# A change to a kernel

A Trainium2 kernel in raw Bass for eight cores. Each change is traced through the code before it is run; then its result is given, and at the end why.

## The inputs

From the reference program:

~~~python
D_MODEL = 1024
BATCH = 1
SEQ = 512
DEPTH = 2
D_MIX = D_MODEL
GLA_HEADS = 4
GLA_DK = 64
GLA_DV = 128
GLA_WIDTH = GLA_HEADS * GLA_DV
GLA_KEY_WIDTH = GLA_HEADS * GLA_DK
GLA_GATE_RANK = 16
GLA_GATE_TEMP = 16.0
GLA_CHUNK = 64
MLA_HEADS = 4
MLA_NOPE = 128
MLA_ROPE = 64
MLA_QK = MLA_NOPE + MLA_ROPE
MLA_DV = 128
MLA_WIDTH = MLA_HEADS * MLA_DV
MLA_Q_RANK = 256
MLA_KV_RANK = 128
ROPE_THETA = 10000.0
Q_BLOCK = 128
EPS = 1e-6
IN_SPLITS = (GLA_KEY_WIDTH, GLA_KEY_WIDTH, GLA_WIDTH, GLA_GATE_RANK, GLA_WIDTH,
             MLA_Q_RANK, MLA_KV_RANK, MLA_ROPE, MLA_WIDTH)
D_IN = sum(IN_SPLITS)
DEPTH_2 = 1
HEAD_DIM = 64
DIL_GROUPS = ((128, 1), (512, 4), (2048, 16))
N_GROUPS = 3
HEADS_PER_GROUP = 4
N_ATTN_HEADS = N_GROUPS * HEADS_PER_GROUP
ATTN_W = N_ATTN_HEADS * HEAD_DIM
ATTN_OUT_W = HEADS_PER_GROUP * HEAD_DIM
BLK = 128
SGU_CHUNK = 128
SGU_GROUPS = 4
SGU_W = 512
SGU_GROUP_W = SGU_W // SGU_GROUPS
N_BRANCH = 2
MEM_LEN = 256
MEM_HEADS = 4
def setup_inputs(seed=0):
    out = dict(first_inputs(seed))
    for name, value in second_inputs(seed + 1).items():
        if name != "x":
            out[name + "_2"] = value
    return out
def setup_inputs(seed=0):
    import zlib
    import numpy as np
    out = dict(_drawn_inputs(seed))
    spreads = {}
    factors = {'b_gla_gate': 8.0,
     'gla_norm_g': 4.099,
     'mla_q_norm_g': 8.0,
     'mla_kv_norm_g': 8.0,
     'q_head_g': 8.0,
     'k_head_g': 8.0,
     'g_mix_2': 6.139,
     'b_gate_2': 3.853,
     'g_sgu_2': 8.0,
     'g_cross_2': 8.0,
     'g_mem_2': 8.0,
     'g_ffn_2': 11.857}
    for name, (base, spread) in spreads.items():
        noise = np.random.default_rng([zlib.crc32(name.encode()), seed]).standard_normal(out[name].shape)
        drawn = base * np.exp(spread * noise) if base else spread * noise
        out[name] = __import__('jax').numpy.asarray(drawn.astype(out[name].dtype))
    for name, factor in factors.items():
        out[name] = (out[name] * factor).astype(out[name].dtype)
    return out
~~~

## The kernel

This version passes the check below. Parts that the changes do not touch are left out, as marked.

~~~python
from contextlib import ExitStack
import numpy as np
import concourse.bass as bass
from concourse import mybir
ALU = mybir.AluOpType
ACT = mybir.ActivationFunctionType
F32 = mybir.dt.float32
F32R = mybir.dt.float32r
I32 = mybir.dt.int32
U32 = mybir.dt.uint32
AX_X = mybir.AxisListType.X
N_CORES = 8
P = 128
S = 512
D = 1024
T = S // P
DK = D // P
KB = 1024
EPS = 1e-6
NEG = -3.0e38
PAD_SCORE = -1.0e30
DEPTH = 2
GH, GDK, GDV, GCH = 4, 64, 128, 64
NCH = S // GCH
MH, NOPE, ROPE, MDV = 4, 128, 64, 128
QK = NOPE + ROPE
QR_RANK, KV_RANK = 256, 128
COL_QK, COL_V, COL_LR, COL_GG, COL_C, COL_MG = 0, 512, 1024, 1040, 1552, 2000
# ... lines 29 to 34 stand in the diff
OWN_ROWS = slice(P - OWN, P)
HALVES = (slice(0, OWN), OWN_ROWS)
DIRECT = ('q2', 'u', 'g', 'bs', 'ba', 'wo2', 'qc', 'oc', 'gu', 'dn')
AW = 768
SGW = 512
# ... lines 40 to 46 stand in the diff
FFW = 256
FFN = FF // FFW
STAGES = 4
HRING = 6
RRING = 3
# ... lines 52 to 57 left out
EARLY_SLOTS = 4
RING_SLOTS = 12
OWN_RING = 4
# ... lines 61 to 63 left out
LOOK = 4
LOOK_DVE = 3
LOOK_DVE_OWN = 4
# ... lines 67 to 91 left out
def weight_units():
    units, blocks = [], {}
    def stream(key, pieces, row0, k_tiles, n, per=2):
        ids = []
        for k0 in range(0, k_tiles, per):
# ... lines 97 to 99 left out
        blocks[key] = ids
# ... lines 101 to 110 left out
        for part_, r in (("wog", 0), ("wom", 512)):
# ... lines 112 to 133 left out
    for part_ in range(1, 3):
# ... lines 135 to 153 left out
        self.known, self.value = known, {}
        self.marks, self.readers, self.bank, self.units = {}, {}, {}, {}
# ... lines 156 to 161 left out
        self.counts, self.sems, self.engine = counts, sems, engine
        self.seen, self.last = {}, (None, 0)
    def wait_ge(self, sem, value):
        if value > self.seen.get(id(sem), 0):
            self.engine.wait_ge(sem, value)
            self.seen[id(sem)] = value
    def mark(self, sem, *key, frees=None, by=1):
        name, value = self.counts.add(sem, (sem,) + key, by)
        self.last = (self.sems[name], value)
        if frees is not None:
            self.counts.readers.setdefault(frees, []).append(self.counts.marks[(sem,) + key])
        return by
    def raises(self, key, frees=None):
        return self.sems[key[0]], self.mark(*key, frees=frees)
def program(nc, ctx, known, a, out):
    c = Counts(known)
    sems = {name: ctx.enter_context(nc.semaphore(name)) for name in SEMAPHORES}
    def done(*key):
        if known is None:
            return None, 0
        name, value = known.marks[key]
        return sems[name], value
    def at(*key):
        return done(*key)[1]
    def sb(name, shape, dt=F32):
        return ctx.enter_context(nc.sbuf_tensor(name, shape, dt))
    ident = sb("ident", [P, P])
# ... lines 189 to 211 left out
    def place(name, shape, at, dt=F32):
# ... lines 213 to 220 left out
    a_hl = place("a_hl", [P, 2, DK, S], A_AT, F32R)
    a_hi, a_lo = a_hl[:, 0], a_hl[:, 1]
    xn = place("xn", [P, T, D], 0)
# ... lines 224 to 304 left out
    SS, RS, RV, RT = 0, 32, 64, 128
    DEN, NMX, RD = 160, 200, 240
    MX2, LSE, AL, SUM2, SLOPE, HEAD_SHIFT = 280, 300, 320, 340, 350, 360
    MEM_SS, MEM_RS, SV_SS, SV_RS, OWN_SS, OWN_RS, OWN_REST = 370, 374, 378, 380, 382, 384, 386
# ... lines 309 to 323 left out
        ps = ps[:, (k % 2) * 2 * P:(k % 2 + 1) * 2 * P]
# ... lines 325 to 348 left out
    units, blocks = weight_units()
    n_units = len(units)
# ... lines 351 to 377 left out
    EARLY = FIRST + 1
    slot_sem.append(IN_FFN)
    slot_sem += [LAST + s for s in range(EARLY_SLOTS)]
    slot_sem[IN_FFN + 1] = TEMP + 1
    IN_RINGS = EARLY + EARLY_SLOTS
# ... lines 383 to 391 left out
    joins = {0: [(s, None, n_units) for s in range(RRING)]
# ... lines 393 to 411 left out
        joins[u_] = [tuple(joining)]
# ... lines 413 to 415 left out
    first_ffn = blocks[("gu", 0)][0][0]
    joins[first_ffn + JOIN_C] = [(s, ("psum_ready", "vc", 2, 1), n_units) for s in
                                 [LAST + half_ + s_ for s_ in range(half_)] + [IN_RINGS + s_ for s_ in range(2 * (HRING - OWN_RING), RING_SLOTS)]]
    for u_, *joining in (
            (first_ffn + JOIN_A, TEMP, ("psum_ready", "bs", 1), n_units),
            (first_ffn + JOIN_A + 1, TEMP + 2, ("psum_ready", "wo2", 1), n_units),
            (first_ffn + JOIN_B, IN_FFN, ("psum_ready", "cs"), n_units),
            (first_ffn + JOIN_B + 1, IN_FFN + 3, ("psum_ready", "cpT"), n_units),
# ... lines 424 to 430 stand in the diff
        slot, event, last_unit = free.pop(0)
        slot_of.append(slot)
        freed_by.append(event)
        free.append((slot, ("w_used" if u in direct else "w_split", u), last_unit))
    def slot_semaphore(n):
        return f"w_raw{n}" if n < FIRST + RING_SLOTS - T else f"load_x{n - (FIRST + RING_SLOTS - T)}"
    def raw_view(u):
        kk, n, _ = units[u]
# ... lines 439 to 447 left out
    for i, (_, name, n) in enumerate(GAINS):
# ... lines 449 to 452 left out
    def gain(name, k):
        return gains[:, row[name] + k:row[name] + k + 1]
    def gains_of(name, n, k=0):
        return gains[:, row[name] + k:row[name] + k + n].unsqueeze(2).to_broadcast([P, n, OWN])
    def own_tiles(ps, n=4):
# ... lines 458 to 464 left out
    def _(engine):
        pe = Engine(c, sems, engine)
        holder, count, done_units, ring = [None] * 8, [0], [0], list(range(8))
        def take(key):
            b = ring[count[0] % len(ring)]
            count[0] += 1
            if holder[b] is not None:
                for reader in (known.readers[holder[b]] if known else []):
                    pe.wait_ge(sems[reader[0]], reader[1])
            holder[b] = key
            c.bank[key] = b
            return psum[:, b, :]
        def skip(n):
            count[0] += n
        def ready(key):
            c.units[key] = done_units[0]
            return pe.mark("psum_ready", *key)
        def transposes(key, pieces, dst_n=P):
            ps = take(key)
            for j, (src, off) in enumerate(pieces):
                n_part, n_free = src.shape[0], src.shape[1]
# ... lines 486 to 492 stand in the diff
            k = 0
            for u, kk in blocks[key]:
                pe.wait_ge(*done("w_split", u))
                wh, wl = (unit_view(r, u, kk, n) for r in (w_hi, w_lo))
                for j in range(kk):
                    if x_key is not None:
                        pe.wait_ge(*done(*x_key, k0 + k))
                    for m in outs:
                        if m not in banks:
                            banks[m] = take(key + (m,))
                        if mode == "tok":
                            xh, xl = sel(hi[:, k0 + k, :], m), sel(lo[:, k0 + k, :], m)
                            pairs = [(xh, wh[:, j, :]), (xh, wl[:, j, :]), (xl, wh[:, j, :])]
                            ps = banks[m][:, 0:n]
                        else:
                            f = slice(m * P, min((m + 1) * P, n))
                            if m in needed:
                                xh, xl = needed_columns(hi[:, k0 + k, :]), needed_columns(lo[:, k0 + k, :])
                            else:
                                xh, xl = hi[:, k0 + k, cols], lo[:, k0 + k, cols]
                            pairs = [(wh[:, j, f], xh), (wh[:, j, f], xl), (wl[:, j, f], xh)]
                            ps = banks[m][0:f.stop - f.start, 0:cols.stop - cols.start]
                            if m in needed:
                                ps = by_six(banks[m][0:f.stop - f.start, :])
                        for i, (lhs, rhs) in enumerate(pairs):
                            ins = nc.tensor.matmul(ps, lhs, rhs, start=(first and k == 0 and i == 0),
                                                   stop=(final and k == total - 1 and i == 2))
                        last = k == total - 1
                        if last and m == outs[-1]:
                            done_units[0] += 1
                        if last:
                            ins.then_inc(sems["psum_ready"], ready(key + (m,)))
                    k += 1
                if k < total:
# ... lines 527 to 534 stand in the diff
                    total = sum(kk for _, kk in blocks[key])
                    k = 0
                    for u, kk in blocks[key]:
                        pe.wait_ge(*done("w_split", u))
                        wh, wl = (unit_view(r, u, kk, 512) for r in (w_hi, w_lo))
                        for j in range(kk):
                            if x_key is not None:
                                pe.wait_ge(*done(*x_key, k0 + k))
                            xh, xl = (x_tile(s_[:, k0 + k, :], t) for s_ in (hi, lo))
                            nc.tensor.matmul(ps, xh, wh[:, j, :], start=(k == 0), stop=False)
# ... lines 545 to 571 stand in the diff
                for k in range(DK):
                    by_vector = l == 0 and t < T - 1
                    if (t == T - 1 or by_vector) and k == 0:
                        pe.wait_ge(sems["xn"], at("xn", nm, t))
                    if k == (0 if t < T - 1 else DK // 2) and not by_vector:
                        pe.wait_ge(sems["xn_act"], at("xn_act", nm, t))
                    if len(banks) <= k // 2:
# ... lines 579 to 581 left out
                    if t % 2 == 1 and k % 2 == 1:
                        ins.then_inc(sems["psum_ready"], ready(("hT", nm, half_, k // 2)))
        def product_by_halves(key, l, n, hi, lo, sel, turned_behind):
            for half_ in range(2):
                banks, k = {}, 0
                for i, (u, kk) in enumerate(blocks[key]):
                    pe.wait_ge(*done("w_split", u))
                    wh, wl = (unit_view(r, u, kk, n) for r in (w_hi, w_lo))
                    for j in range(kk):
                        pe.wait_ge(*done("x_split", ("norm", l), half_, k))
                        for m in (2 * half_, 2 * half_ + 1):
# ... lines 593 to 599 left out
                            if k == DK - 1:
                                if m == T - 1:
                                    done_units[0] += 1
                                ins.then_inc(sems["psum_ready"], ready(key + (m,)))
# ... lines 604 to 611 left out
        pe.wait_ge(sems["const"], at("const", "ident"))
        pe.wait_ge(sems["load_gains"], at("load_gains"))
        transposes(("gains",), [(g_rows[0:NROW, :], 0)])
        for l in range(DEPTH):
            nm = ("norm", l)
            t0 = FIRST_TILE[l]
            if l == 0:
                half_transposes(l, 0)
            sel, needed = (token_tile, ()) if l == 0 else (mixed_tile, range(4))
# ... lines 621 to 630 left out
                ins.then_inc(sems["psum_ready"], ready(("logit", l, m)))
# ... lines 632 to 650 left out
                                ins.then_inc(sems["psum_ready"], ready(("gs", l, tp, par)))
# ... lines 652 to 664 left out
                    ins.then_inc(sems["psum_ready"], ready(("gu", l, tp, cc)))
# ... lines 666 to 679 left out
                                    ins.then_inc(sems["psum_ready"], ready(("go", l, tp, par)))
# ... lines 681 to 695 left out
                                        ins.then_inc(sems["psum_ready"], ready(("go", l, tp, par)))
# ... lines 697 to 740 left out
            def mla_scores(h):
                pe.wait_ge(sems["qkT"], at("qkT", l, "qr", h // 2))
                r = HALVES[h % 2]
                for tiles in (range(t0, 2), range(2, T)) if h == 0 else (range(t0, T),):
# ... lines 745 to 747 left out
                    for i, ps, n, tok in sums:
                        ins = nc.tensor.matmul(ps[:, 0:n], q_rt[r, h // 2, tok], k_rt[r, h // 2, 0:n],
                                               start=False, stop=True)
                        ins.then_inc(sems["psum_ready"], ready(("s", l, h, i)))
            def mla_turn(h):
                for i in range(t0, T):
                    pe.wait_ge(*done("probs", l, h, i))
# ... lines 755 to 757 left out
            def mla_out(h):
# ... lines 759 to 763 left out
                for j in range(T):
                    pe.wait_ge(*done("probs_t", l, h, j))
# ... lines 766 to 768 left out
                ins.then_inc(sems["psum_ready"], ready(("pv", l, h)))
            mla_scores(0)
            for h in range(MH):
                if h + 1 < MH:
                    mla_scores(h + 1)
                else:
                    between(T - 1, 6, 1)
                mla_turn(h)
# ... lines 777 to 788 stand in the diff
            total = sum(kk for _, kk in blocks[key])
            k = 0
            for u, kk in blocks[key]:
                pe.wait_ge(*done("w_raw", u))
                raw = raw_view(u).rearrange("p (k n) -> p k n", k=kk)
                for j in range(kk):
                    pe.wait_ge(*done(*wait(k)))
# ... lines 796 to 802 left out
            ins.then_inc(sems["psum_ready"], ready(key))
            c.marks[("w_used", u)] = c.marks[("psum_ready",) + key]
        def turn(key, parts, by=fold):
            ps = take(("T",) + key)
            m = 0
            for part_, n in parts:
                pe.wait_ge(*done("staged", *part_))
# ... lines 810 to 813 left out
            ins.then_inc(sems["psum_ready"], ready(("T",) + key))
        def own_transposes(nm, b):
            ps = take(("hT", nm, b))
            pe.wait_ge(sems["own_x"], at("own_x", nm, b))
            for k in range(DK // 2):
                at_ = (b * DK // 2 + k) * P
                ins = nc.tensor.transpose(ps[:, k * OWN:(k + 1) * OWN], x[OWN_ROWS, T - 1, at_:at_ + P],
                                          ident[OWN_ROWS, OWN_ROWS])
            ins.then_inc(sems["psum_ready"], ready(("hT", nm, b)))
        def own_mix(k):
# ... lines 824 to 834 stand in the diff
        for g in (1, 2, 0):
            ps = take(("ds", g))
            for pr in range(2):
                pe.wait_ge(sems["k2_copied"], at("k2_copied", 2 * g + pr))
                for hh in range(2):
                    r = slice(64 * hh, 64 * hh + 64)
                    ins = nc.tensor.matmul(ps[r, pr * KEYS:(pr + 1) * KEYS], q2[r, 2 * g + pr, :],
                                           k2[r, 2 * g + pr, :], start=True, stop=True)
            ins.then_inc(sems["psum_ready"], ready(("ds", g)))
        product(("v2n",), "tok", range(1, 3), 256, a_hi, a_lo)
        own_product(("u",), own_mix, mix_ready)
        pe.wait_ge(sems["mix_split"], at("mix_split", "run"))
# ... lines 847 to 849 left out
        ps = take(("wsT",))
        for g in range(4):
            ins = nc.tensor.transpose(ps[:, g * OWN:(g + 1) * OWN], ws[:, g, :], ident[0:OWN, 0:OWN])
        ins.then_inc(sems["psum_ready"], ready(("wsT",)))
        for b in range(4):
# ... lines 855 to 857 left out
            if b == 1:
# ... lines 859 to 864 left out
                ins.then_inc(sems["psum_ready"], ready(("mix",)))
# ... lines 866 to 875 left out
        ps = take(("dv",))
# ... lines 877 to 879 left out
        for g in range(3):
            pe.wait_ge(*done("pt2", g))
# ... lines 882 to 891 left out
        ins.then_inc(sems["psum_ready"], ready(("dv",)))
# ... lines 893 to 913 left out
        ps = take(("cs",))
# ... lines 915 to 918 left out
        ins.then_inc(sems["psum_ready"], ready(("cs",)))
# ... lines 920 to 926 left out
        ps = take(("cpv",))
# ... lines 928 to 933 left out
        ins.then_inc(sems["psum_ready"], ready(("cpv",)))
# ... lines 935 to 963 left out
    def _(engine):
        act = Engine(c, sems, engine)
        rounded, look_ahead = [0], [LOOK]
        def round_until(n):
            while rounded[0] < min(n, n_units):
                u = rounded[0]
                rounded[0] += 1
                if u in direct:
                    continue
                kk, n_, _ = units[u]
                act.wait_ge(*done("w_raw", u))
                if ring_before(u) is not None:
                    act.wait_ge(*done("w_used", ring_before(u)))
                nc.scalar.activation(w_hi[:, ring_row(u), 0:kk * n_], raw_view(u),
                    ACT.Copy).then_inc(sems["w_hi"], act.mark("w_hi", u))
        def bank_of(*key, look=None):
            if known is not None:
                round_until(known.units[key] + (look or look_ahead[0]))
# ... lines 982 to 988 stand in the diff
            nc.scalar.activation(xn[:, t, first:D], x[:, t, first:D], ACT.Copy,
                scale=st[:, RS + t:RS + t + 1]).then_inc(sems["xn_act"], act.mark("xn_act", nm, t))
        def square_half(nm, t):
            act.wait_ge(*done("x_half", nm))
            nc.scalar.activation(xn[:, t, 0:D // 2], x[:, t, 0:D // 2], ACT.Square,
                accum_out=st[:, HALF:HALF + 1]).then_inc(sems["half_squares"], act.mark("half_squares", nm))
        def square_tile(nm, t, begin=0):
            act.wait_ge(*done("x", nm, t))
# ... lines 997 to 1004 stand in the diff
                if t == tiles[0]:
# ... lines 1006 to 1011 stand in the diff
                ps = bank_of("hT", nm, half_, k // 2, look=look)
                if l > 0 and half_ == 0 and k >= GH:
# ... lines 1014 to 1024 stand in the diff
            n_q = (T - t0) * P
            first_units = [u for u, _ in blocks[("c", l)]]
            if l == 0:
                square_tile(nm, 0)
                square_tile(nm, 1)
                round_until(first_units[0] + 1)
                square_tile(nm, 2)
# ... lines 1032 to 1049 left out
            for t in range(T):
                ps = bank_of("c", l, t)
                if t == 0 and l > 0:
                    act.wait_ge(sems["y_split"], at("y_split", 0, 7))
                nc.scalar.activation(cbuf[:, t, :], ps[:, 0:C_W + RANK], ACT.Copy).then_inc(sems["c_copied"],
                    act.mark("c_copied", l, t, frees=("c", l, t)))
            for t in range(T):
                ps = bank_of("v", l, t)
                nc.scalar.activation(v_g[:, t, :], ps, ACT.Copy).then_inc(sems["v_copied"], act.mark("v_copied", l,
# ... lines 1059 to 1064 left out
            nc.scalar.activation(lr_t[:, :], ps[0:RANK, :], ACT.Copy).then_inc(sems["lr_copied"],
                act.mark("lr_copied", l, frees=("lrT", l)))
            for m in range(4):
                ps = bank_of("qk", l, m)
                if l == 0 or m >= 2:
                    nc.scalar.activation(whole(qk_t[:, m, :], l), whole(ps, l, True), ACT.Copy).then_inc(sems["qk_copied"],
                        act.mark("qk_copied", l, m, frees=("qk", l, m)))
                else:
                    for dst, src in needed_pieces(qk_t[:, m, :], ps):
                        nc.scalar.activation(dst, src, ACT.Copy).then_inc(sems["qk_copied"], act.mark("qk_copied", l,
# ... lines 1075 to 1099 left out
                    act.wait_ge(sems["psum_ready"], at("psum_ready", "s", l - 1, MH - 1, T - 1))
# ... lines 1101 to 1167 left out
            turned = ([("kn", h, k_nt) for h in range(MH)] + [("kr", m, k_rt) for m in range(2)]
                      + [("qn", 0, q_nt), ("qn", 1, q_nt), ("qr", 0, q_rt), ("qn", 2, q_nt), ("qn", 3, q_nt),
                         ("qr", 1, q_rt)])
            for what, h, dst in turned:
# ... lines 1172 to 1174 left out
                scale = gain((what[0] + "_head_g", l), 0) if what[1] == "n" else 1.0
                n_tok = S if what[0] == "k" else n_q
                nc.scalar.activation(dst[:, h, 0:n_tok], ps[:, 0:n_tok], ACT.Copy, scale=scale).then_inc(sems["qkT"],
# ... lines 1178 to 1188 left out
            def turn(h, j):
                ps = bank_of("pT", l, h, j)
                seen = slice((max(j, t0) - t0) * P, n_q)
                nc.scalar.activation(probs_t[:, j, seen], ps[:, seen],
                    ACT.Copy).then_inc(sems["probs_t"], act.mark("probs_t", l, h, j, frees=("pT", l, h, j)))
            def normalise_last(h):
                col = RD + h * T + T - 1
                act.wait_ge(sems["one_over"], at("one_over", l, h, T - 1))
                nc.scalar.activation(probs[:, h % 2, T - 1, :], probs[:, h % 2, T - 1, :], ACT.Copy,
                    scale=st[:, col:col + 1]).then_inc(sems["probs_act"], act.mark("probs_act", l, h, T - 1))
# ... lines 1199 to 1201 left out
            for h in range(MH):
# ... lines 1203 to 1211 left out
                nc.scalar.activation(a_hi[:, GH + h, :], ytmp[:, h % 2, :], ACT.Copy).then_inc(sems["y_hi"],
# ... lines 1213 to 1215 left out
        def round_past(key, look):
            if known is not None:
                round_until(known.units[key] + look)
        def own_squares(nm, look):
            round_past(*look)
            act.wait_ge(sems["own_x"], at("own_x", nm, 1))
            nc.scalar.activation(own_sq[OWN_ROWS, :], x[OWN_ROWS, T - 1, :], ACT.Square,
                accum_out=st[OWN_ROWS, OWN_SS:OWN_SS + 1]).then_inc(sems["own_squares"], act.mark("own_squares", nm))
        def own_norm(nm, look):
# ... lines 1225 to 1232 stand in the diff
        for m in range(4):
            ps = bank_of("k2p", m)
            nc.scalar.activation(k2[:, 2 + m, :], ps[:, 0:KEYS], ACT.Copy).then_inc(sems["k2_copied"],
                act.mark("k2_copied", 2 + m, frees=("k2p", m)))
        for m in range(2):
            ps = bank_of("k2n", m)
            nc.scalar.activation(k2[:, m, :], ps[:, 0:KEYS], ACT.Copy).then_inc(sems["k2_copied"],
                act.mark("k2_copied", m, frees=("k2n", m)))
        ps = bank_of("T", "q2")
        nc.scalar.activation(q2[:, :, :], own_tiles(ps, 6), ACT.Copy, scale=0.125).then_inc(sems["q2_copied"],
            act.mark("q2_copied", frees=("T", "q2")))
        for t in range(2):
            ps = bank_of("v2p", t)
            nc.scalar.activation(v2[:, t, 256:AW], ps, ACT.Copy).then_inc(sems["v2_copied"],
# ... lines 1247 to 1263 left out
        for t in (1, 2):
            ps = bank_of("v2n", t)
            nc.scalar.activation(v2[:, t - 1, 0:256], ps[:, 0:256], ACT.Copy).then_inc(sems["v2_copied"],
                act.mark("v2_copied", "n", t, frees=("v2n", t)))
        ps = bank_of("sv", 0)
        nc.scalar.activation(sv[:, :], ps, ACT.Gelu_apprx_tanh).then_inc(sems["sv_gelu"],
            act.mark("sv_gelu", frees=("sv", 0)))
        ps = bank_of("T", "u")
        nc.scalar.activation(u_t[:, :, :], own_tiles(ps), ACT.Gelu_apprx_tanh).then_inc(sems["u_gelu"],
            act.mark("u_gelu", frees=("T", "u")))
        ps = bank_of("wsT")
        nc.scalar.activation(w_st[:, :, :], own_tiles(ps), ACT.Copy).then_inc(sems["wst_copied"],
# ... lines 1276 to 1289 left out
        for kp in range(4):
            ps = bank_of("mT", kp)
            for k in (2 * kp, 2 * kp + 1):
                nc.scalar.activation(m_hl[:, 0, k, :], ps[:, k % 2 * 256:k % 2 * 256 + 256], ACT.Copy,
                    scale=gain("mem", k)).then_inc(sems["m_hi"], act.mark("m_hi", k))
        ps = bank_of("dv")
# ... lines 1296 to 1304 left out
        ps = bank_of("T", "qc")
        nc.scalar.activation(qc_t[:, :, :], own_tiles(ps), ACT.Copy).then_inc(sems["qc_copied"],
            act.mark("qc_copied", frees=("T", "qc")))
        ps = bank_of("cs")
# ... lines 1309 to 1318 left out
        ps = bank_of("cpT")
        nc.scalar.activation(pct[:, :, :].rearrange("p m i -> p (m i)"), ps, ACT.Copy).then_inc(sems["pct"],
            act.mark("pct", frees=("cpT",)))
        ps = bank_of("cpv")
        nc.scalar.activation(yc[:, :, :], own_tiles(ps), ACT.Copy).then_inc(sems["yc"], act.mark("yc", frees=("cpv",)))
        own_norm("ffn", (("oc", 1), HRING))
        def put_on_stage(i, look):
            ps = bank_of("gu", i, look=look)
            before = staged[staged.index(("gu", i)) - STAGES]
            act.wait_ge(sems["psum_ready"], at("psum_ready", "T", *before))
# ... lines 1329 to 1332 left out
        for i in range(FFN):
            look = 2 if i >= FFN - 2 else HRING - 1
# ... lines 1335 to 1350 left out
        nc.scalar.activation(xn[OWN_ROWS, T - 1, 0:D // 2], xn[OWN_ROWS, T - 1, 0:D // 2], ACT.Copy,
            scale=st[OWN_ROWS, OWN_RS:OWN_RS + 1]).then_inc(sems["result_act"], act.mark("result_act"))
    @block.vector
    def _(engine):
# ... lines 1355 to 1358 left out
        def split_low(u):
            kk, n_, _ = units[u]
# ... lines 1361 to 1366 left out
        def lo_until(n):
            while split[0] < min(n, n_units):
                if on_dve[split[0]] and split[0] not in direct:
                    split_low(split[0])
                split[0] += 1
        def lo_past(key, look=None):
            if known is not None:
                lo_until(known.units[key] + (look or look_ahead[0]))
        def bank_of(*key, look=None):
            lo_past(key, look)
            dve.wait_ge(sems["psum_ready"], at("psum_ready", *key))
            return bank(key)
        def rsqrt(n, scale, sig, first=0, ss=SS, to=RS, rest=-0.5 * EPS, part_=slice(0, P)):
# ... lines 1380 to 1406 left out
        def split_lo(sig, lo, src, hi, frees=None, scalar=None):
            if scalar is None:
                v.tensor_tensor(lo, src, hi.bitcast(F32), ALU.subtract).then_inc(*dve.raises(sig, frees=frees))
            else:
                v.scalar_tensor_tensor(out=lo, in0=src, scalar=scalar, in1=hi.bitcast(F32), op0=ALU.mult,
                    op1=ALU.subtract).then_inc(*dve.raises(sig, frees=frees))
        def norm_tile(nm, t):
            rest = -0.5 * EPS
            if t == T - 1 and nm != norms[0]:
                rest = st[:, HALF + 1:HALF + 2]
                dve.wait_ge(sems["half_squares"], at("half_squares", nm))
                v.tensor_scalar(rest, st[:, HALF:HALF + 1], -0.5 / D, -0.5 * EPS, ALU.mult,
                    ALU.add).then_inc(sems["dve_step"], dve.mark("dve_step"))
            dve.wait_ge(sems["x_squares"], at("x_squares", nm, t))
            rsqrt(1, 1.0 / D, ("x_rs", nm, t), first=t, rest=rest)
            if t == T - 1:
                dve.wait_ge(*dve.last)
                v.tensor_scalar(xn[:, t, 0:D // 2], x[:, t, 0:D // 2], st[:, RS + t:RS + t + 1], None,
                    ALU.mult).then_inc(sems["xn"], dve.mark("xn", nm, t))
        def first_tile(nm, t):
            norm_tile(nm, t)
            if t < T - 1:
                dve.wait_ge(*dve.last)
                v.tensor_scalar(xn[:, t, :], x[:, t, :], st[:, RS + t:RS + t + 1], None,
                    ALU.mult).then_inc(sems["xn"], dve.mark("xn", nm, t))
        def split_half(l, half_, ks, look=None):
            nm = ("norm", l)
            for k in ks:
                ps = bank_of("hT", nm, half_, k // 2, look=-1)
                dve.wait_ge(sems["x_hi"], at("x_hi", nm, half_, k | 1))
# ... lines 1437 to 1448 stand in the diff
                v.tensor_tensor(x[:, t, b * 512:(b + 1) * 512], x[:, t, b * 512:(b + 1) * 512], ps,
                    ALU.add).then_inc(sems["dve_step"], dve.mark("dve_step", frees=key + (b, t)))
        def residual_tile(key, halves, nm, t, first=0):
            if t == first:
                dve.wait_ge(*dve.last)
            for b in halves:
                ps = bank_of(*key, b, t, look=2)
                name = ("x", nm, t) if b == 1 else ("x_half", nm) if t == T - 1 else STEP
                v.tensor_tensor(x[:, t, b * 512:(b + 1) * 512], x[:, t, b * 512:(b + 1) * 512], ps,
                    ALU.add).then_inc(*dve.raises(name, frees=key + (b, t)))
# ... lines 1459 to 1534 left out
        for l in range(DEPTH):
            nm = ("norm", l)
            t0 = FIRST_TILE[l]
# ... lines 1538 to 1551 left out
                    residual_tile(("wom", l - 1), (0, 1), nm, t)
                    norm_tile(nm, t)
                residual_tile(("wom", l - 1), (0,), nm, T - 1)
                split_half(l, 0, range(GH))
                residual_tile(("wom", l - 1), (1,), nm, T - 1)
# ... lines 1557 to 1569 left out
            dve.wait_ge(sems["psum_ready"], at("psum_ready", "hT", nm, 1, DK // 2 - 1))
# ... lines 1571 to 1669 left out
                        dve.wait_ge(sems["psum_ready"], at("psum_ready", "go", l, tp - 1, par))
# ... lines 1671 to 1756 left out
            def maxima(h):
                for i in range(t0, T):
# ... lines 1759 to 1763 left out
                    v.tensor_tensor_reduce(out=ps[:, 0:n], in0=ps[:, 0:n], in1=unseen(l, i),
                        scale=-QK ** (-0.5), scalar=-NEG, op0=ALU.add, op1=ALU.min,
# ... lines 1766 to 1782 left out
            for h in range(MH):
# ... lines 1784 to 1808 left out
                dve.wait_ge(sems["y_hi"], at("y_hi", l, GH + h))
# ... lines 1810 to 1826 left out
        def own_split(nm, b):
# ... lines 1828 to 1830 left out
            v.tensor_tensor(own_g[:, own, :], own_tiles(ps, DK // 2), gains_of(nm, DK // 2, b * DK // 2),
                ALU.mult).then_inc(sems["own_gained"], dve.mark("own_gained", nm, b, frees=("hT", nm, b)))
# ... lines 1833 to 1844 left out
        def put_on_stage(key, n=512, look=None):
            ps = bank_of(*key, look=look)
            before = staged.index(key) - STAGES
            if before >= 0:
                last_turn = ("T", "q2") if staged[before][0] == "q2" else ("T",) + staged[before]
# ... lines 1850 to 1863 stand in the diff
        look_ahead[0] = LOOK_DVE_OWN
        put_on_stage(("q2", 0), 384)
        put_on_stage(("q2", 1), 384)
        dve.wait_ge(sems["load_mem"], at("load_memory"))
# ... lines 1868 to 1879 left out
        for g in (1, 2, 0):
            ps = bank_of("ds", g)
            for pr in range(2):
                tile = 2 * g + pr
                dve.wait_ge(*dve.last)
                v.scalar_tensor_tensor(out=p2[:, tile, :], in0=dist[:, g, :], scalar=st[:, SLOPE + tile:SLOPE + tile + 1],
                    in1=ps[:, pr * KEYS:(pr + 1) * KEYS], op0=ALU.mult, op1=ALU.add).then_inc(sems["attn_bias"],
# ... lines 1887 to 1931 left out
        ps = bank_of("mix")
# ... lines 1933 to 1943 left out
        ps = bank_of("dp", 2)
# ... lines 1945 to 1976 left out
        ps = bank_of("cs")
# ... lines 1978 to 1990 left out
        for i in range(FFN):
            if i + 1 < FFN:
                lo_past(("gu", i + 1), 2 if i + 2 == FFN else None)
            look = (2 if i == FFN - 2 else 1) if i >= FFN - 2 else LOOK_DVE_OWN
# ... lines 1995 to 1997 left out
                dve.wait_ge(sems["psum_ready"], at("psum_ready", "dn", i - 3, 1))
# ... lines 1999 to 2016 left out
    def _(engine):
# ... lines 2018 to 2029 left out
        def lo_until(n):
            while split[0] < min(n, n_units):
                u = split[0]
                split[0] += 1
                if on_dve[u]:
                    continue
                kk, n_, _ = units[u]
                pool.wait_ge(sems["w_hi"], at("w_hi", u))
                if ring_before(u) is not None:
                    pool.wait_ge(*done("w_used", ring_before(u)))
                g.tensor_tensor(w_lo[:, ring_row(u), 0:kk * n_], raw_view(u), w_hi[:, ring_row(u),
                    0:kk * n_].bitcast(F32), ALU.subtract).then_inc(sems["w_split"], pool.mark("w_split", u))
# ... lines 2042 to 2067 left out
        for group, cols, first in ((0, slice(0, P), -P), (0, slice(P, 2 * P), -P - 1),
                                   (1, slice(0, P), -3 * P), (1, slice(P, 2 * P), -P),
                                   (2, slice(0, P), -3 * P), (2, slice(P, 2 * P), -P)):
            part_ = dist[:, group, cols]
            pool.wait_ge(*pool.last)
            g.iota(part_.bitcast(I32), [[2, cols.stop - cols.start]], base=first, channel_multiplier=-2).then_inc(
                sems["pool_step"], pool.mark("pool_step"))
            pool.wait_ge(*pool.last)
            g.tensor_copy(part_, part_.bitcast(I32)).then_inc(sems["pool_step"], pool.mark("pool_step"))
# ... lines 2077 to 2081 left out
    def _(engine):
# ... lines 2083 to 2088 left out
        def load_units(n):
            while loaded[0] < min(n, n_units):
                u = loaded[0]
                kk, n_, _ = units[u]
                if freed_by[u] is not None:
                    sp.wait_ge(*done(*freed_by[u]))
# ... lines 2095 to 2115 left out
        put("load_small", ws[:, :, :], a["w_sgu_own"].rearrange("g t s -> t g s"))
        load_units(2 * RRING + EARLY_SLOTS)
        sp.wait_ge(*done("w_split", RRING + EARLY_SLOTS - 1))
        put("load_place_sg_b", pad_keys[:, :, :].rearrange("p w k -> p (w k)"), spread(a["pad"][S:S + 2 * KEYS], P), key=("pad_read",))
        def load_past(*key, look=LOOK):
# ... lines 2121 to 2127 stand in the diff
        put("load_mem", g_fin[:, :], spread(a["g_final_2"], P), key=("load_g_fin",))
        load_units(n_units)
        for b, ready in enumerate(("result_act", "result")):
            half_ = slice(b * D // 2, (b + 1) * D // 2)
            sp.wait_ge(sems[ready], at(ready))
            put("stored", out[:, half_], xn[OWN_ROWS, T - 1, half_])
# ... lines 2134 to 2136 left out
def packed_weights(inputs):
    units, _ = weight_units()
    out = np.zeros((len(units), P, UNIT), np.float32)
    for u, (kk, n, pieces) in enumerate(units):
        at = 0
# ... lines 2142 to 2147 left out
def core_inputs(core, x_all, positions, w_sgu, b_sgu):
# ... lines 2149 to 2154 left out
    tiles = np.concatenate([first[0::2], first[1::2], second[0::2], second[1::2]])
# ... lines 2156 to 2176 left out
    for core in range(N_CORES):
# ... lines 2178 to 2182 left out
    for _ in range(2):
# ... lines 2184 to 2192 left out
    for core in range(N_CORES):
# ... lines 2194 to 2196 left out
~~~

## The check

Each version is built for the chip and then run in the instruction-level simulator with its race detector on. The run must end, and the outputs must be finite and agree with the reference within bounds. A version can fail by a data race, a semaphore race, a deadlock, NaN or inf, wrong values, a read of memory that it has not written, or a refusal by the build. The simulator fills memory that was never written with NaN and refuses most reads of bytes that still belong to an earlier tile. The race detector takes semaphore waits and drains, with what follows from them, as order. Queue order serves between TensorE's matmuls and transposes, except in the row-tile case below; on another engine it does not order a compute instruction's write after an earlier compute instruction's read, whatever the distance. It also counts as data races, when nothing orders them, two engines on one PSUM bank and 32-partition quadrant, reads included; two matmuls from different row tiles of one tiling mode into one bank and quadrant; and two Pool instructions in which different Q7 cores both read or both write the same 16 partitions, the cores being counted from each operand's start partition. A wait on an engine's compute instruction covers its earlier compute instructions. Most reads of SBUF or PSUM bytes last written under another tensor's name are refused, padding included.

## Change 1, to the kernel above

~~~diff
--- before.py
+++ after.py
@@ -29,6 +29,7 @@
 C_W = QR_RANK + KV_RANK + ROPE
 RANK = 16
 FIRST_TILE = (0, 1)
+OUT_ORDER = ((0, 1, 2, 3), (1, 3, 2))
 BETWEEN = ({0: 0, 1: 1, 2: 2}, {0: 1, 2: 2})
 AT = T + 3
 OWN = 64
@@ -40,7 +41,6 @@
 COL2_U, COL2_SV, COL2_G = 3 * AW, 3 * AW + SGW, 3 * AW + 2 * SGW
 KEYS = 2 * P
 KEPT = 3 * P
-MIX_COLUMNS = [(1, slice(0, P)), (2, slice(2 * P, 3 * P)), (3, slice(P, 2 * P))]
 MEM = 256
 CH = 4
 FF = 2816
@@ -424,7 +424,7 @@
             (first_ffn + JOIN_B + 2, IN_FFN + 1, ("psum_ready", "cpv"), n_units)):
         joins[u_] = joins.get(u_, []) + [tuple(joining)]
     u_ = first_own + JOIN_R
-    joins[u_] = joins.get(u_, []) + [(IN_RINGS + s_, ("psum_ready", "wom", 1, 1, T - 1), n_units) for s_ in range(2 * (HRING - OWN_RING))]
+    joins[u_] = joins.get(u_, []) + [(IN_RINGS + s_, ("psum_ready", "wom", 1, 1, OUT_ORDER[1][-1]), n_units) for s_ in range(2 * (HRING - OWN_RING))]
     slot_of, freed_by, free = [], [], []
     for u in range(n_units):
         free = [entry for entry in joins.get(u, []) + free if entry[2] >= u]
@@ -486,7 +486,7 @@
                 ins = nc.tensor.transpose(ps[0:n_free, off:off + n_part], src, ident[0:n_part, 0:n_part])
             ins.then_inc(sems["psum_ready"], ready(key))
         def product(key, mode, outs, n, hi, lo, x_key=None, sel=token_tile, cols=slice(0, S), k0=0,
-                    banks=None, final=True, needed=()):
+                    banks=None, final=True, needed=(), behind=None):
             first = banks is None
             banks = banks or {}
             total = sum(kk for _, kk in blocks[key])
@@ -527,8 +527,10 @@
                     done_units[0] += 1
                     ins.then_inc(sems["w_used"], pe.mark("w_used"))
                 c.marks[("w_used", u)] = c.marks[("w_used",) if k < total else ("psum_ready",) + key + (outs[-1],)]
+                if behind is not None and k == behind[0]:
+                    behind[1]()
             return banks
-        def product_by_token(keys, tiles, hi, lo, x_key=None, k0=0):
+        def product_by_token(keys, tiles, hi, lo, x_key=None, k0=0, last=T - 1):
             for t in tiles:
                 for key in keys:
                     ps = take(key + (t,))
@@ -545,27 +547,28 @@
                             nc.tensor.matmul(ps, xh, wl[:, j, :], start=False, stop=False)
                             ins = nc.tensor.matmul(ps, xl, wh[:, j, :], start=False, stop=(k == total - 1))
                             k += 1
-                        if t == T - 1:
+                        if t == last:
                             done_units[0] += 1
                             if k < total:
                                 ins.then_inc(sems["w_used"], pe.mark("w_used"))
                                 c.marks[("w_used", u)] = c.marks[("w_used",)]
                     ins.then_inc(sems["psum_ready"], ready(key + (t,)))
-                    if t == T - 1:
+                    if t == last:
                         c.marks[("w_used", u)] = c.marks[("psum_ready",) + key + (t,)]
-        def norm_transposes(nm, tiles):
-            banks = []
-            for t, cols in tiles:
-                for k in range(DK):
-                    if t == T - 1 and k == 0:
-                        pe.wait_ge(sems["xn"], at("xn", nm, t))
-                    if k == (0 if t < T - 1 else DK // 2):
-                        pe.wait_ge(sems["xn_act"], at("xn_act", nm, t))
-                    if len(banks) < DK:
-                        banks.append(take(("hT", nm, k)))
-                    ins = nc.tensor.transpose(banks[k][:, cols], xn[:, t, k * P:(k + 1) * P], ident[:, :])
-                    if t == T - 1:
-                        ins.then_inc(sems["psum_ready"], ready(("hT", nm, k)))
+        def mix_transposes(part_, t):
+            per = 2 if part_ == "a" else 4
+            for k in range(DK):
+                if t == T - 1 and k == 0:
+                    pe.wait_ge(sems["xn"], at("xn", "mix", t))
+                if k == (0 if t < T - 1 else DK // 2):
+                    pe.wait_ge(sems["xn_act"], at("xn_act", "mix", t))
+                if len(turned[part_]) <= k // per:
+                    turned[part_].append(take(("hT", "mix", part_, k // per)))
+                at_ = (k % per) * (KEPT - P if part_ == "a" else P) + (P if t == T - 1 else 0)
+                ins = nc.tensor.transpose(turned[part_][k // per][:, at_:at_ + P], xn[:, t, k * P:(k + 1) * P], ident[:, :])
+                if t > 1 and k % per == per - 1:
+                    ins.then_inc(sems["psum_ready"], ready(("hT", "mix", part_, k // per)))
+        turned = {"a": [], "b": []}
         def half_transposes(l, half_):
             nm, banks = ("norm", l), []
             for t in (2 * half_, 2 * half_ + 1):
@@ -777,12 +780,14 @@
                 if h in BETWEEN[l]:
                     between(BETWEEN[l][h], 5, 2)
                 mla_out(h)
-            out_of = [("wom", l, 0), ("wom", l, 1)]
-            product_by_token(out_of, range(t0, T - 1), a_hi, a_lo, x_key=("y_split", l), k0=GH)
-            product_by_token(out_of[0:1], [T - 1], a_hi, a_lo, k0=GH)
+            out_of, *early, last = [("wom", l, 0), ("wom", l, 1)], *OUT_ORDER[l]
+            product_by_token(out_of, early, a_hi, a_lo, x_key=("y_split", l), k0=GH, last=last)
+            if l + 1 == DEPTH:
+                mix_transposes("a", 1)
+            product_by_token(out_of[0:1], [last], a_hi, a_lo, k0=GH, last=last)
             if l + 1 < DEPTH:
                 half_transposes(l + 1, 0)
-            product_by_token(out_of[1:2], [T - 1], a_hi, a_lo, k0=GH)
+            product_by_token(out_of[1:2], [last], a_hi, a_lo, k0=GH, last=last)
         def own_product(key, lhs, wait, n=512, ps=None, first=True, final=True):
             if ps is None:
                 ps = take(key)
@@ -824,11 +829,12 @@
             return mix_own[:, k, :]
         def mix_ready(k):
             return ("mix_split",)
-        norm_transposes("mix", MIX_COLUMNS)
-        product(("k2p",), "feat", range(4), 512, a_hi, a_lo, x_key=("x_split", "mix"), cols=slice(0, KEYS))
+        mix_transposes("a", 3)
+        product(("k2p",), "feat", range(4), 512, a_hi, a_lo, x_key=("x_split", "mix", "a"), cols=slice(0, KEYS),
+                behind=(3 * DK // 4, lambda: mix_transposes("b", 2)))
         for b in range(2):
             own_product(("q2", b), own_mix, mix_ready, n=384)
-        product(("k2n",), "feat", range(2), 256, a_hi, a_lo, cols=slice(P, KEPT))
+        product(("k2n",), "feat", range(2), 256, a_hi, a_lo, x_key=("x_split", "mix", "b"), cols=slice(P, KEPT))
         turn(("q2",), [(("q2", 0), 384), (("q2", 1), 384)])
         product(("v2p",), "tok", range(2), 512, a_hi, a_lo)
         pe.wait_ge(sems["q2_copied"], at("q2_copied"))
@@ -982,7 +988,6 @@
             act.wait_ge(sems["psum_ready"], at("psum_ready", *key))
             return bank(key)
         xn_shared = (("norm", 1), "mix")
-        before = {("norm", 1): ("wom", 0, 1, 3), "mix": ("wom", 1, 1, 3)}
         def scale_tile(nm, t):
             first = 0 if t < T - 1 else D // 2
             act.wait_ge(sems["x_rs"], at("x_rs", nm, t))
@@ -997,8 +1002,7 @@
             nc.scalar.activation(xn[:, t, begin:D], x[:, t, begin:D], ACT.Square,
                 accum_out=st[:, SS + t:SS + t + 1]).then_inc(sems["x_squares"], act.mark("x_squares", nm, t))
         def norm_squares(nm, tiles):
-            if known is not None:
-                round_until(known.units[before[nm]] + HRING - 4)
+            round_until(first_units[1] + 1)
             for t in tiles:
                 if t == T - 1:
                     square_half(nm, t)
@@ -1006,6 +1010,13 @@
                     act.wait_ge(*done("xn_free", nm))
                 square_tile(nm, t, D // 2 if t == T - 1 else 0)
                 scale_tile(nm, t)
+        def round_mix(part_):
+            per, cols = (2, slice(0, KEYS)) if part_ == "a" else (4, slice(KEYS, KEPT))
+            n_tok = cols.stop - cols.start
+            for k in range(DK):
+                ps = bank_of("hT", "mix", part_, k // per, look=-1)
+                nc.scalar.activation(a_hi[:, k, cols], ps[:, k % per * n_tok:(k % per + 1) * n_tok], ACT.Copy,
+                    scale=gain("mix", k)).then_inc(sems["x_hi"], act.mark("x_hi", "mix", part_, k))
         def round_half(l, half_, ks, look=-1):
             nm = ("norm", l)
             for k in ks:
@@ -1014,11 +1025,6 @@
                     act.wait_ge(sems["psum_ready"], at("psum_ready", "wom", l - 1, 1, T - 1))
                 nc.scalar.activation(half_columns(a_hi[:, k, :], l, half_), half_of_bank(ps, k, l), ACT.Copy,
                     scale=gain(nm, k)).then_inc(sems["x_hi"], act.mark("x_hi", nm, half_, k))
-        def norm_round(nm, gname, n_tok=S):
-            for k in range(DK):
-                ps = bank_of("hT", nm, k, look=HRING - 4 + (k >= 4) + (k >= 6))
-                nc.scalar.activation(a_hi[:, k, 0:n_tok], ps[:, 0:n_tok], ACT.Copy, scale=gain(gname, k)).then_inc(sems["x_hi"],
-                    act.mark("x_hi", nm, k))
         for l in range(DEPTH):
             nm = ("norm", l)
             t0 = FIRST_TILE[l]
@@ -1225,8 +1231,19 @@
             round_past(*look)
             own_squares(nm, look)
         look_ahead[0] = HRING
-        norm_squares("mix", range(1, T))
-        norm_round("mix", "mix", KEPT)
+        mix_units = [u for u, _ in blocks[("k2p",)]]
+        round_until(mix_units[1] + 1)
+        act.wait_ge(*done("xn_free", "mix"))
+        square_tile("mix", 1)
+        scale_tile("mix", 1)
+        square_half("mix", 3)
+        square_tile("mix", 3, D // 2)
+        scale_tile("mix", 3)
+        round_until(mix_units[3] + 1)
+        round_mix("a")
+        square_tile("mix", 2)
+        scale_tile("mix", 2)
+        round_mix("b")
         act.wait_ge(*act.last)
         nc.scalar.activation(run_hl[:, 0].rearrange("p k (q i) -> p k q i", q=2), run_columns(a_hi),
             ACT.Copy).then_inc(sems["mix_hi"], act.mark("mix_hi", "run"))
@@ -1437,12 +1454,15 @@
                 split_lo(("x_split", nm, half_, k), half_columns(a_lo[:, k, :], l, half_), half_of_bank(ps, k, l),
                          half_columns(a_hi[:, k, :], l, half_), frees=("hT", nm, half_, k // 2) if k % 2 == 1 else None,
                          scalar=gain(nm, k))
-        def norm_split(nm, gname, n_tok=S):
+        def split_mix(part_):
+            per, cols = (2, slice(0, KEYS)) if part_ == "a" else (4, slice(KEYS, KEPT))
+            n_tok = cols.stop - cols.start
             for k in range(DK):
-                ps = bank_of("hT", nm, k, look=2 + k // 2)
-                dve.wait_ge(sems["x_hi"], at("x_hi", nm, k))
-                split_lo(("x_split", nm, k), a_lo[:, k, 0:n_tok], ps[:, 0:n_tok], a_hi[:, k, 0:n_tok],
-                         frees=("hT", nm, k), scalar=gain(gname, k))
+                ps = bank_of("hT", "mix", part_, k // per, look=-1)
+                dve.wait_ge(sems["x_hi"], at("x_hi", "mix", part_, k - k % per + per - 1))
+                split_lo(("x_split", "mix", part_, k), a_lo[:, k, cols], ps[:, k % per * n_tok:(k % per + 1) * n_tok],
+                         a_hi[:, k, cols], frees=("hT", "mix", part_, k // per) if k % per == per - 1 else None,
+                         scalar=gain("mix", k))
         def residual(key, b, tiles):
             for t in tiles:
                 ps = bank_of(*key, b, t, look=2)
@@ -1850,14 +1870,20 @@
                 dve.wait_ge(sems["psum_ready"], at("psum_ready", *last_turn))
             v.tensor_copy(stage_of(key)[:, 0:n], ps[:, 0:n]).then_inc(sems["staged"],
                 dve.mark("staged", *key, frees=key))
-        for t in range(1, T):
+        for t in OUT_ORDER[1][:-1]:
             residual_tile(("wom", DEPTH - 1), (0, 1), "mix", t, first=1)
             norm_tile("mix", t)
-        norm_split("mix", "mix", KEPT)
+        lo_until(blocks[("k2p",)][1][0] + 1)
+        residual_tile(("wom", DEPTH - 1), (0,), "mix", 2)
+        lo_until(blocks[("k2p",)][3][0] + 1)
+        residual_tile(("wom", DEPTH - 1), (1,), "mix", 2)
+        split_mix("a")
+        norm_tile("mix", 2)
         dve.wait_ge(*dve.last)
         own_columns = slice(2 * P - OWN, 2 * P)
         v.tensor_tensor(mix_own[:, :, :], a_hi[:, :, own_columns].bitcast(F32), a_lo[:, :, own_columns].bitcast(F32),
             ALU.add).then_inc(sems["mix_split"], dve.mark("mix_split"))
+        split_mix("b")
         dve.wait_ge(sems["mix_hi"], at("mix_hi", "run"))
         v.tensor_copy(run_hl[:, 1].rearrange("p k (q i) -> p k q i", q=2), run_columns(a_lo)).then_inc(
             sems["mix_split"], dve.mark("mix_split", "run"))
@@ -2121,7 +2147,7 @@
             if known is not None:
                 load_units(known.units[key] + look)
             sp.wait_ge(sems["psum_ready"], at("psum_ready", *key))
-        load_past("hT", "mix", DK - 1, look=20)
+        load_past("hT", "mix", "b", 1, look=20)
         put("load_place_sg_b", sg_b[:, :, :].rearrange("p g t -> p (g t)"), spread(a["b_sgu_own"].rearrange("g t -> (g t)"), P))
         put("load_mem", mem[:, :, :], a["mem_2"][0].rearrange("(t p) d -> p t d", p=P), key=("load_memory",))
         load_past("hT", "ffn", 1, look=EARLY - HRING)
~~~

### Trace

1. The diff in order:
   - `OUT_ORDER` added: layer 1 output tiles run 1, 3, 2. `MIX_COLUMNS` removed.
   - The join event of slots `IN_RINGS+s_` becomes `("wom",1,1,2)`.
   - `product` gets `behind`; `product_by_token` gets `last`.
   - `norm_transposes` becomes `mix_transposes`: part "a" has 4 PSUM banks, "b" has 2.
   - The tail of layer 1 on PE: `mix_transposes("a",1)` goes between the `wom` tiles; `k2p` carries "b"; `k2n` gets an `x_key`.
   - ACT: `norm_squares` rounds to `first_units[1]+1`; `round_mix` replaces `norm_round`; squares run in order 1, 3, then 2 after part "a".
   - DVE: `split_mix` replaces `norm_split`; residuals are reordered; `split_mix("b")` comes after `mix_own`.
   - SP: `load_past` waits on `("hT","mix","b",1)`.

2. Layout of the new banks.
   - Part "a": `per=2`, `at_ = (k%2)*256 + (128 if t==3)`. For k=0, tile 1 is at 0:128 and tile 3 at 128:256; for k=1, 256:384 and 384:512; k=7 fills bank 3 the same way. 512 fp32 is exactly one bank.
   - Part "b": `per=4`, `(k%4)*128`, last 384:512.
   - Readers slice `k % per * n_tok` with n_tok 256 or 128, which matches. Columns of `a_hi` are tile 1 at 0:128, tile 3 at 128:256, tile 2 at 256:384, as in the deleted `MIX_COLUMNS`.

3. Do ACT and DVE meet in one bank? DVE waits for `x_hi` at `k - k % per + per - 1`, the last ACT read of that bank. PE signals only when `t > 1 and k % per == per - 1`, after its last write there. No overlap remains, and `frees` by DVE covers ACT through that same wait.

4. Bank turnover. Early `wom` takes four banks (call them 0-3), hT "a" 4-7, `wom(0,2)` bank 0, `wom(1,2)` bank 1, and `k2p` banks 2-5. Banks 4 and 5 are released by `x_split` a1 and a3. Part "b" takes 6 and 7, released by a5 and a7. DVE reaches a7 without needing anything from `k2p`, so PE is not caught in a cycle.

5. May `round_mix("a")` overwrite `a_hi` while `wom` still reads it? The hT "a" increments come from `mix_transposes("a", 3)`, issued after both halves of `wom` tile 2. TensorE matmuls complete in program order, so the `psum_ready` wait closes it.

6. Weight ring. Let the four `wom` units be W..W+3 and `k2p` W+4..W+7, assuming neighbouring order (the stream body is partly left out). `mix_units[1]+1` is W+6, the same bound as the old `known.units[...]+HRING-4` = W+4+2. Rounding to W+7 needs W+1 used, at `wom(1,0,2)`. PE reaches that after `xn_act` of tile 1, which ACT has issued earlier. DVE's `lo_until` to W+7 comes after residual (0,) of tile 2, and needs `w_hi` W+7, issued by ACT after `scale_tile("mix",3)`; its `x_rs` is from `norm_tile` 3, earlier on DVE. Nothing waits backward.

7. Tile 2 path. DVE `norm_tile("mix",2)` waits for `x_squares` 2, which ACT issues after `round_mix("a")`; ACT's `scale_tile` 2 then lets PE's "b" transposes go at k=6 of `k2p`. By that time DVE has split all of "a". With two k-tiles per unit, k is 2, 4, 6, 8 at the test, so `k == behind[0]` holds once.

8. Temporaries of `rsqrt`: are they rewritten while an earlier call still reads? `norm_tile` 3 first waits for `half_squares`, which follows `x_half`, raised by DVE after `norm_tile` 1. `norm_tile` 2 follows the same kind of chain through `x` mix 2. Both are covered.

9. `xn`: `square_tile` writes scrap there and `scale_tile` rewrites it. The wait on `x_rs` follows DVE's wait on `x_squares`, so the scrap write has finished. For tile 3's left half DVE waits on `half_squares`. `xn_free` precedes the first write.

10. `mix_own`: DVE waits on `dve.last` (the end of `rsqrt` for tile 2), which covers every "a" split before it, and reads columns 192:256, all in part "a". Sound. PE's `mix_ready` waits for the first `mix_split` value, raised here.

11. The run copy. The order on DVE is now: wait `dve.last`; `mix_own`; `split_mix("b")`; `dve.wait_ge(sems["mix_hi"], at("mix_hi", "run"))`; `v.tensor_copy(run_hl[:, 1]..., run_columns(a_lo))`. Formerly all splits stood before the `dve.last` wait, so that wait also covered this copy. What now orders the "b" writes of `a_lo[:, k, 256:384]` before the copy reads them?

12. The only wait between is `mix_hi`. ACT raises it after `round_mix("b")` and `act.wait_ge(*act.last)`, a wait on itself. In `round_mix("b")` ACT waits on `psum_ready` only, and PE's "b" transposes depend on `xn_act` and on "a" splits. No link in that chain waits for an "b" `x_split`. The wait therefore does not cover DVE's "b" splits; for k=7 the split is the copy's direct predecessor on DVE.

13. Does the queue order it? The Trainium skill's VectorE page says the drain does not make a same-engine read-after-write safe: without a semaphore the tail of the preceding output is read stale.

14. Does `run_columns` reach 256:384? Its body is left out. The printed lines point to it: ACT's matching copy of `run_columns(a_hi)` is placed behind `round_mix("b")`; the view has q=2 parts; and `tiles` puts evens and odds of the second half in tiles 2 and 3, so a contiguous run containing tile 3's own tokens needs tile 2, which is part "b". The read overlaps the unwaited writes.

15. Remaining places. `k2n` reads 128:384 and waits on `x_split` "b" for each k. `v2n` comes later on PE. `load_past("hT","mix","b",1)` is a key that exists. The join event follows the new last tile.

16. The rings, banks and handshakes hold up. The forecast is a data race on `a_lo`: DVE's `split_mix("b")` writes against DVE's run copy, unordered on every schedule. The residual doubt is the hidden body of `run_columns`.

Verdict before the run: it fails with a data race (chance of passing: 10 in 100).

### Result

The version failed with a data race.

~~~text
RaceCondition: Single-core race (core 0)
READ(a_hl) without proper synchronization with prior op WRITE(a_hl) which is DVE instruction #670, but this READ is only synchronized with DVE instructions through #668.
Prior Instruction I-6117 : DVE TensorScalarPtr wait:S[x_hi]>=44 out=[dt.float32r@a_hl_set+4352:[[8192, 128], [1, 128]]] in=[dt.float32@psum_set+1024:[[4096, 128], [1, 128]], dt.float32@gains_set+32:[[84, 128], [1, 1]], dt.float32@a_hl_set+256:[[8192, 128], [1, 128]]] op0=AluOpType.mult reverse0=False op1=AluOpType.subtract reverse1=False apply_transpose=False is_tensor_scalar_addr=False is_scalar_tensor_tensor=True is_tensor_tensor_scan=False negate_second_output=False  update:S[x_split]++1
Current Instruction I-6128 : DVE TensorCopy wait:S[mix_hi]>=1 out=[dt.float32r@run_hl_set+1024:[[2048, 128], [1, 1024]]] in=[dt.float32@a_hl_set+4288:[[8192, 128], [512, 8], [128, 2], [1, 64]]]  update:S[mix_split]++1
~~~

## Trying a fix

Steps 11 to 14 found this. WRITE #670 at 4352 is `a_lo` k=0, column 256, from `split_mix("b")`; the READ from 4288 takes columns 192:256 and 320:384. DVE's own waits reach only #668. The run copy needs a wait on the last split.

~~~diff
--- before.py
+++ after.py
@@ -1885,4 +1885,5 @@
             ALU.add).then_inc(sems["mix_split"], dve.mark("mix_split"))
         split_mix("b")
+        dve.wait_ge(*dve.last)
         dve.wait_ge(sems["mix_hi"], at("mix_hi", "run"))
         v.tensor_copy(run_hl[:, 1].rearrange("p k (q i) -> p k q i", q=2), run_columns(a_lo)).then_inc(
~~~

After `split_mix("b")`, `dve.last` holds the `x_split` count of k=7, so the new wait covers all eight "b" writes and `mix_own` before `run_columns(a_lo)` is read. It waits only for work DVE has already issued, so it adds no cycle, and no count changes. The risk is a second fault that this first message hid, in the weight rings, the `rsqrt` temporaries or left-out readers; the trace found those orders sound. Chance of passing: 86 in 100.

The patched version passed the check.

The pass confirms that the missing self-wait was the only fault the check finds in this change; the patched version was not run on a chip. The patch cures the fault: the run copy now waits for the last b split. All of change 1 stays.

## Why change 1 failed

In the starting kernel `norm_split("mix", "mix", KEPT)` stood before `dve.wait_ge(*dve.last)`, so that one wait protected both `mix_own` and the run copy. The rule comes from the message and the skill's VectorE page: queue order does not make a same-engine read-after-write safe. Harm on a chip is unclear: the page reports that one intervening DVE op removes staleness, and only the k=7 split is adjacent to the copy.

The trace in hindsight. The forecast was right, and by the real cause. Steps 11 and 12 decided it.

Recounted, and they hold: banks of 512 fp32 in step 2, `k2p` on banks 2 to 5 in step 4's own numbering, the single hit at k=6 in step 7.

Step 14 rested on the unprinted body of `run_columns`; the message settles that it reaches part "b". Step 6 assumed neighbouring unit order, and step 8 an unprinted `rsqrt` body. The patched version, which differs by one wait, shows no failure there in the simulator.

To carry over. When a change moves part of a group of Vector writes behind the engine's self-wait, check every later Vector read of those bytes for a wait that covers the moved writes. A semaphore from another engine counts only if its chain includes a wait on the last of those writes or on a later Vector instruction.
